# A change to a kernel

A Trainium2 kernel in Tile. Each change is traced through the code before it is run; then its result is given, and at the end why.

## The inputs

From the reference program:

~~~python
D_MODEL = 1024
BATCH = 1
SEQ = 512
DEPTH = 1
N_MEM = 256
EPS = 1e-6
MLSTM_HEADS = 4
MLSTM_HEAD_DIM = D_MODEL // MLSTM_HEADS
MLSTM_DIM = MLSTM_HEADS * MLSTM_HEAD_DIM
MLSTM_CHUNK = 128
CONV_WIDTH = 4
SGU_GROUPS = 8
SGU_GROUP_DIM = D_MODEL // SGU_GROUPS
SGU_DIM = SGU_GROUPS * SGU_GROUP_DIM
SGU_CHUNK = 128
N_BRANCH = 2
IN_WIDTHS = (2 * MLSTM_DIM, MLSTM_DIM, MLSTM_DIM, MLSTM_HEADS, MLSTM_HEADS, SGU_DIM, SGU_DIM, N_BRANCH * D_MODEL)
IN_DIM = sum(IN_WIDTHS)
SPLIT_POINTS = tuple(int(s) for s in np.cumsum(IN_WIDTHS)[:-1])
XATTN_HEADS = 4
XATTN_HEAD_DIM = D_MODEL // XATTN_HEADS
XATTN_DIM = XATTN_HEADS * XATTN_HEAD_DIM
MOE_GROUPS = 4
EXPERTS_PER_GROUP = 8
N_EXPERTS = MOE_GROUPS * EXPERTS_PER_GROUP
MOE_TOPK = 2
EXPERT_FF = D_MODEL // 2
MOE_BLOCK = 128
kernel_name = 'hybrid_mlstm_sgu_xattn_hmoe'
~~~

The reference program's inputs, by name, type and shape:

~~~text
x: float32 [1, 512, 1024]
mem: float32 [1, 256, 1024]
norm_mix_g: float32 [1, 1024]
w_in: float32 [1, 1024, 8200]
b_gate: float32 [1, 2048]
b_if: float32 [1, 8]
conv_w: float32 [1, 4, 2048]
conv_b: float32 [1, 2048]
mh_norm_g: float32 [1, 1024]
sgu_norm_g: float32 [1, 1024]
w_s: float32 [1, 8, 128, 128]
b_s: float32 [1, 8, 128]
w_out: float32 [1, 1024, 1024]
norm_x_g: float32 [1, 1024]
norm_mem_g: float32 [1, 1024]
w_xq: float32 [1, 1024, 1024]
w_xkv: float32 [1, 1024, 2048]
w_xo: float32 [1, 1024, 1024]
norm_moe_g: float32 [1, 1024]
w_rg: float32 [1, 1024, 4]
b_rg: float32 [1, 4]
w_re: float32 [1, 1024, 32]
b_re: float32 [1, 32]
w1: float32 [1, 32, 1024, 512]
w3: float32 [1, 32, 1024, 512]
w2: float32 [1, 32, 512, 1024]
norm_f_g: float32 [1024]
~~~

## The kernel

This version passes the check below. Parts that the changes do not touch are left out, as marked.

~~~python
from collections import deque
from contextlib import ExitStack
import numpy as np
import concourse.bass as bass
import concourse.tile as tile
from concourse import mybir
from concourse._compat import with_exitstack
import concourse._compat as _compat
def _warn_once_fixed(msg, *args, **kwargs):
    pass
_compat.warn_once_per_call_stack = _warn_once_fixed
_compat.log.warn_once_per_call_stack = _warn_once_fixed
try:
    import concourse.bass as _b
    _b.log.warn_once_per_call_stack = _warn_once_fixed
except Exception:
    pass
F32 = mybir.dt.float32
F32R = mybir.dt.float32r
BF = mybir.dt.bfloat16
I32 = mybir.dt.int32
AF = mybir.ActivationFunctionType
OP = mybir.AluOpType
AX = mybir.AxisListType
P = 128
D = 1024
S = 512
T = S // P
NMEM = 256
TM = NMEM // P
H = 4
DH = 256
EPS = 1e-6
NE = 32
FF = 512
CAP = 64
BIG = 1e30
SLOT = 2048
NSLOT = 18
LATE = 15
NAMES = {}
@with_exitstack
def trunk(ctx: ExitStack, tc: tile.TileContext, a: dict, out: bass.AP, dbg=None):
    nc = tc.nc
    PE, DV, AC, PO = nc.tensor, nc.vector, nc.scalar, nc.gpsimd
    cst = ctx.enter_context(tc.tile_pool(name="cst", bufs=1))
    big = ctx.enter_context(tc.tile_pool(name="big", bufs=1))
    psp = ctx.enter_context(tc.tile_pool(name="psp", bufs=1, space=bass.MemoryType.PSUM))
    ctx.enter_context(tc.manual_schedule())
    def dump(name, ap):
        if dbg is not None and name in dbg:
            nc.sync.dma_start(dbg[name], ap)
    def view(pool, shape, dt, name, tag, bufs, width):
        free = shape[1:]
        NAMES.setdefault(tag, set()).add(name)
        n = int(np.prod(free))
        t = pool.tile([P, n], dt, name=name, tag=tag, bufs=bufs, padded_shape=[P, width])[0:shape[0]]
        if len(free) == 2:
            t = t.rearrange("p (a b) -> p a b", b=free[1])
        elif len(free) == 3:
            t = t.rearrange("p (a b c) -> p a b c", b=free[1], c=free[2])
        return t
    def slot(shape, dt=F32, name="m8"):
        return view(big, shape, dt, name, "m8", NSLOT, SLOT * (2 if dt == BF else 1))
    def k4(shape, dt=F32, name="k4"):
        return view(big, shape, dt, name, "k4", 5, 1028)
    def k2(shape, dt=F32, name="k2"):
        return view(big, shape, dt, name, "k2", 9, (S + 3) * (2 if dt == BF else 1))
    def sm(shape, dt=F32, name="sm"):
        return view(big, shape, dt, name, "sm", 24, 16)
    def md(shape, dt=F32, name="md"):
        return view(big, shape, dt, name, "md", 5, 128)
    def bank(shape, dt=F32, name="ps"):
        return view(psp, shape, dt, name, "ps", 8, 512)
    def rows(w, r0, n, c0, nc_):
        return w[r0:r0 + n, c0:c0 + nc_].rearrange("(k p) c -> p k c", p=P)
    w_in, w_out, w_xq, w_xkv, w_xo = (a[n][0] for n in ("w_in", "w_out", "w_xq", "w_xkv", "w_xo"))
    x_sb = cst.tile([P, T, D], F32, name="x_sb")
    xr = a["x"][0].rearrange("(t p) d -> p t d", p=P)
    def load_x(t):
        nc.sync.dma_start(x_sb[:, t], xr[:, t])
    load_x(0)
    def bcast(v, n, tl):
        nc.gpsimd.dma_start(tl, bass.AP(tensor=v.tensor, offset=v.offset, ap=[[0, P], [1, n]]))
    def gain(name, src, eng=None):
        g = k4([P, D], name=name)
        (eng or nc.gpsimd).dma_start(g, bass.AP(tensor=src.tensor, offset=src.offset, ap=[[0, P], [1, D]]))
        return g
    g_mix = gain("g_mix", a["norm_mix_g"], nc.scalar)
    ident = cst.tile([P, P], F32, name="ident")
    PO.memset(ident, 0.0)
    PO.affine_select(ident, ident, pattern=[[-1, P]], base=0, channel_multiplier=1,
                     compare_op=OP.not_equal, fill=1.0)
    mhalf = cst.tile([P, 16], F32, name="mhalf")
    PO.memset(mhalf, -0.5)
    class Stream:
        def __init__(self, items):
            self.items, self.raw, self.cut = items, {}, {}
        def load(self, i):
            if i < len(self.items) and i not in self.raw:
                w, r0, c0 = self.items[i]
                t = slot([P, 4, 512], name="raw")
                nc.sync.dma_start(t, rows(w, r0, 512, c0, 512))
                self.raw[i] = t
        def split(self, i):
            if i < len(self.items) and i not in self.cut:
                self.load(i)
                raw = self.raw[i]
                hi = slot([P, 4, 512], F32R, name="whi")
                lo = slot([P, 4, 512], F32R, name="wlo")
                for q in range(2):
                    s = slice(2 * q, 2 * q + 2)
                    AC.copy(hi[:, s], raw[:, s])
                    DV.tensor_sub(lo[:, s], raw[:, s], hi[:, s].bitcast(F32))
                self.cut[i] = (hi, lo)
        def at(self, i):
            self.split(i)
            return self.cut[i]
        def ahead(self, i):
            self.split(i + 1)
            self.load(i + 2)
            self.load(i + 3)
    Q0, V0, O0, I0, U0, SV0, G0 = 0, 2048, 3072, 4096, 4104, 5128, 6152
    order = []
    def blk(w, c0):
        order.extend([(w, 0, c0), (w, 512, c0)])
    for hb in range(2):
        c = hb * 512
        for c0 in (V0, Q0, Q0 + 1024, O0, G0):
            blk(w_in, c0 + c)
    for c0 in (SV0, SV0 + 512):
        blk(w_in, c0)
    for hb in range(2):
        blk(w_in, U0 + hb * 512)
# ... lines 135 to 145 left out
    ws = Stream(order)
    pos = [0]
    def nxt():
        r = ws.at(pos[0])
        pos[0] += 1
        return r
    def ahead():
        ws.ahead(pos[0] - 1)
    side = deque()
    def pump(n=1):
        while n > 0 and side:
            try:
                next(side[0])
                n -= 1
            except StopIteration:
                side.popleft()
    def drain():
        pump(10 ** 6)
    def rstd_of(ssq, n, width, r=None):
        m = sm([P, n], name="ms")
        DV.tensor_scalar(m, ssq, 1.0 / width, EPS, op0=OP.mult, op1=OP.add)
        if r is None:
            r = sm([P, n], name="rs")
        PO.tensor_tensor(r, m, mhalf[:, :n], op=OP.pow)
        return r
    def norm_tok(src, g, dst):
        ssq = sm([P, 1], name="ssq")
        AC.activation(dst, src, AF.Square, accum_out=ssq)
        r = rstd_of(ssq, 1, D)
        DV.scalar_tensor_tensor(dst, src, r, g, op0=OP.mult, op1=OP.mult)
    def transposed(src, hi, lo, t):
        ps = bank([P, 4, P], name="pT")
        for k in range(4):
            PE.transpose(ps[:, k], src[:, k * P:(k + 1) * P], ident)
        ts = slice(t * P, (t + 1) * P)
        AC.copy(hi[:, :, ts], ps)
        DV.tensor_sub(lo[:, :, ts], ps, hi[:, :, ts].bitcast(F32))
    def xparts(n=S):
        return ([slot([P, 4, n], F32R, name=f"xh{i}") for i in range(2)],
                [slot([P, 4, n], F32R, name=f"xl{i}") for i in range(2)])
    def turn(xs, parts, t):
        for i in range(2):
            transposed(xs[:, i * 512:(i + 1) * 512], parts[0][i], parts[1][i], t)
    def norms(n, src, g, parts):
        xs = {}
        for t in range(n + 2):
            if t >= 2:
                turn(xs.pop(t - 2), parts, t - 2)
            if t < n:
                xs[t] = k4([P, D], name="xs")
                norm_tok(src(t), g, xs[t])
            yield
    def three(ps, lh, ll, rh, rl, first, last):
        PE.matmul(ps, lh, rh, start=first, stop=False)
        PE.matmul(ps, ll, rh, start=False, stop=False)
        PE.matmul(ps, lh, rl, start=False, stop=last)
    def tok_unit(ps, parts, kh, w, t, first, last, mid=None):
        hi, lo = w
        ts = slice(t * P, (t + 1) * P)
        for k in range(4):
            if k == 2 and mid:
                mid(t)
            three(ps, parts[0][kh][:, k, ts], parts[1][kh][:, k, ts], hi[:, k], lo[:, k],
                  first and k == 0, last and k == 3)
# ... lines 210 to 224 left out
    def block_T(parts, evac, pumps=1, n=S):
        ps = {}
        for kh in range(2):
            hi, lo = nxt()
            ahead()
            for m in range(4):
# ... lines 231 to 233 left out
                for k in range(4):
                    first, last = kh == 0 and k == 0, kh == 1 and k == 3
                    xh, xl = parts[0][kh][:, k], parts[1][kh][:, k]
                    PE.matmul(ps[m], hi[:, k, ms], xh, start=first, stop=False)
                    PE.matmul(ps[m], hi[:, k, ms], xl, start=False, stop=False)
                    PE.matmul(ps[m], lo[:, k, ms], xh, start=False, stop=last)
                if kh == 1:
                    evac(m, ps[m])
                pump(pumps)
    ws.load(0)
    load_x(1)
    ws.load(1)
    load_x(2)
    load_x(3)
    xn = xparts()
    x0 = {}
    def norm0(t):
        x0[t] = k4([P, D], name="xs")
        norm_tok(x_sb[:, t], g_mix, x0[t])
    vrow = md([96, P], name="vrow")
    nc.sync.dma_start(vrow[0:64], a["conv_w"][0].rearrange("j (c p) -> (j c) p", p=P))
    nc.sync.dma_start(vrow[64:80], a["conv_b"][0].rearrange("(c p) -> c p", p=P))
    nc.sync.dma_start(vrow[80:88], a["b_s"][0])
    nc.sync.dma_start(vrow[88:96], a["norm_moe_g"][0].rearrange("(c p) -> c p", p=P))
    vec = cst.tile([P, 96], F32, name="vec")
    wif = cst.tile([P, 8, 8], F32, name="wif")
    nc.sync.dma_start(wif, w_in[:, I0:I0 + 8].rearrange("(k p) c -> p k c", p=P))
    bif = cst.tile([64, 1], F32, name="bif")
    b_if = a["b_if"]
    nc.sync.dma_start(bif[0:4], b_if[0, 0:4].rearrange("(h o) -> h o", o=1))
    nc.sync.dma_start(bif[32:36], b_if[0, 4:8].rearrange("(h o) -> h o", o=1))
    norm0(0)
    turn(x0[0], xn, 0)
    ws.split(0)
    norm0(1)
    maskbig = md([P, P], name="maskbig")
    PO.memset(maskbig, 0.0)
    PO.affine_select(maskbig, maskbig, pattern=[[1, P]], base=0, channel_multiplier=-1,
                     compare_op=OP.is_ge, fill=BIG)
    sel_ = k2([4, 4, P], name="sel_")
    PO.memset(sel_, 1.0)
    PO.affine_select(sel_, sel_, pattern=[[-1, 4], [0, P]], base=0, channel_multiplier=1,
                     compare_op=OP.is_equal, fill=0.0)
    sel = k2([4, 4, P], F32R, name="sel")
    ones_r = md([4, P], name="ones_r")
    PO.memset(ones_r, 1.0)
    def pre0(t):
        if t + 2 < T:
            norm0(t + 2)
        if t + 1 < T:
            turn(x0[t + 1], xn, t + 1)
    vt = {}
    qk = {}
    og = {}
    ya = {}
    g_mh = None
    def v_block(hb):
        for hh in range(2):
            vt[2 * hb + hh] = k4([P, T, DH + 1], name="v")
            PO.memset(vt[2 * hb + hh][:, :, DH:DH + 1], 1.0)
        def evac(t, ps):
            for hh in range(2):
                AC.copy(vt[2 * hb + hh][:, t, 0:DH], ps[:, hh * DH:(hh + 1) * DH])
        block_tok(xn, evac, pre=pre0 if hb == 0 else None)
    def qk_block(hb, which):
        dst = slot([P, 4, S], name="qk")
        qk[which, hb] = dst
        def evac(m, ps):
            cb = which * 8 + hb * 4 + m
            xp = k2([P, S + 3], name="xp")
            PO.memset(xp[:, 0:3], 0.0)
            AC.copy(xp[:, 3:], ps)
            acc = k2([P, S], name="cacc")
            AC.activation(acc, ps, AF.Identity, bias=vec[:, 64 + cb:65 + cb],
# ... lines 308 to 313 left out
        def silu(m):
            if m >= 0:
                AC.activation(dst[:, m], accs[m], AF.Silu)
# ... lines 317 to 319 left out
    def if_block():
# ... lines 321 to 341 left out
        AC.activation(e, e, AF.Exp, scale=-1.0)
        AC.activation(e, e, AF.Ln, bias=1.0)
        DV.scalar_tensor_tensor(f, f, 0.0, e, op0=OP.min, op1=OP.subtract)
        yield
        lf = k2([4, S], name="glf")
        AC.copy(lf, f)
        b = k2([4, S], name="gb")
        for j in range(T):
            js = slice(j * P, (j + 1) * P)
            DV.tensor_tensor_scan(b[:, js], ones_r, lf[:, js], 0.0, op0=OP.mult, op1=OP.add)
        ap = gi
        DV.tensor_sub(ap, ap, b)
        mx = k2([4, S], name="mx")
        mt = lf
        for j in range(T):
            js = slice(j * P, (j + 1) * P)
            ini = 0.0 if j == 0 else mt[:, j * P - 1:j * P]
            DV.tensor_tensor_scan(mx[:, js], ap[:, js], ap[:, js], ini, op0=OP.max, op1=OP.max)
            DV.tensor_add(mt[:, js], b[:, js], mx[:, js])
        yield
        off = k4([4, 6, P], name="off")
        n = 0
        srcs = {}
        for i in range(T):
            cur = ap[:, i * P:(i + 1) * P]
            srcs[i, i] = cur
            for j in range(i + 1, T):
                DV.tensor_scalar(off[:, n], cur, b[:, j * P - 1:j * P], None, op0=OP.add)
                cur = off[:, n]
                srcs[i, j] = cur
                n += 1
        yield
        yield
        pc = bank([P, 14, 4], name="pcol")
        for n, kk in enumerate(sorted(srcs)):
            PE.transpose(pc[:, n], srcs[kk], ident[0:4, 0:4])
        for j in range(T):
            PE.transpose(pc[:, 10 + j], mt[:, j * P:(j + 1) * P], ident[0:4, 0:4])
        cols = cst.tile([P, 14, 4], F32, name="cols")
        AC.copy(cols[:, 0:10], pc[:, 0:10])
        AC.activation(cols[:, 10:14], pc[:, 10:14], AF.Exp, scale=-1.0)
        idx = {kk: n for n, kk in enumerate(sorted(srcs))}
        AC.copy(sel, sel_)
        mxh, mxl = k2([4, S], F32R, name="mxh"), k2([4, S], F32R, name="mxl")
        AC.copy(mxh, mx)
        DV.tensor_sub(mxl, mx, mxh.bitcast(F32))
        gates["g"] = (mxh, mxl, cols, idx)
    gates = {}
    def mlstm(hb):
        mxh, mxl, cols, idx = gates["g"]
        hns = slot([P, T, 512], name="ya")
        ya[hb] = hns
        yield
        for hh in range(2):
            h = 2 * hb + hh
            q, k = qk[0, hb], qk[1, hb]
            mb = bank([P, S], name="mb")
            PE.matmul(mb, sel[:, h], mxh, start=True, stop=False)
            PE.matmul(mb, sel[:, h], mxl, start=False, stop=True)
            st = {}
            for i in range(T):
                n = (T - i) * P
                ps = bank([P, S], name="sc")[:, 0:n]
                for c in range(2):
                    PE.matmul(ps, k[:, 2 * hh + c, i * P:(i + 1) * P], q[:, 2 * hh + c, i * P:],
                              start=c == 0, stop=c == 1)
                de = k2([P, S], name="de")
                dg = md([P, P], name="dg")
                DV.tensor_tensor(dg, mb[:, i * P:(i + 1) * P], maskbig, op=OP.add)
                for j in range(i, T):
                    AC.activation(de[:, (j - i) * P:(j - i + 1) * P],
                                  dg if j == i else mb[:, j * P:(j + 1) * P], AF.Exp, scale=-1.0,
                                  bias=cols[:, idx[i, j], h:h + 1])
                st[i] = k2([P, n], name="st")
                DV.scalar_tensor_tensor(st[i], ps, DH ** -0.5, de[:, 0:n], op0=OP.mult, op1=OP.mult)
                yield
            for j in range(T):
                ps = bank([P, S], name="pv")
                for i in range(j + 1):
                    PE.matmul(ps[:, 0:DH + 1], st[i][:, (j - i) * P:(j - i + 1) * P],
# ... lines 422 to 436 left out
    def o_block(hb):
        og[hb] = slot([P, T, 512], name="og")
        def evac(t, ps):
            AC.activation(og[hb][:, t], ps, AF.Sigmoid)
        block_tok(xn, evac)
    def gate_evac(c0, use):
        bg = k2([P, 512], name="bg")
        bcast(a["b_gate"][0, c0:c0 + 512], 512, bg)
        def evac(t, ps):
            z = k2([P, 512], name="gz")
            DV.tensor_tensor(z, ps, bg, op=OP.add)
            AC.activation(z, z, AF.Sigmoid)
            use(t, z)
        return evac
    def gated(hb):
        for t in range(T):
            DV.tensor_mul(ya[hb][:, t], ya[hb][:, t], og[hb][:, t])
            yield
# ... lines 455 to 458 left out
        PO.affine_select(wsn, wsn, pattern=[[0, 8], [-1, P]], base=0, channel_multiplier=1,
                         compare_op=OP.is_ge, fill=0.0)
        sgw["t"] = slot([P, 8, P], name="wsT")
        for _ in range(4):
# ... lines 463 to 484 left out
        def use(t, z, hb=hb):
            DV.tensor_mul(og[hb][:, t], og[hb][:, t], z)
# ... lines 487 to 491 left out
    svq = cst.tile([P, 2, T], F32, name="svq")
    def sv_block(hb):
        sv[hb] = slot([P, T, 512], name="sv")
        def evac(t, ps):
            AC.activation(sv[hb][:, t], ps, AF.Gelu_apprx_tanh)
            sq = k2([P, 512], name="sq")
            AC.activation(sq, sv[hb][:, t], AF.Square, accum_out=svq[:, hb, t:t + 1])
        block_tok(xn, evac)
# ... lines 500 to 510 left out
    def u_block(hb):
        ub[hb] = slot([P, T, 512], name="ub")
        def evac(t, ps):
            AC.activation(ub[hb][:, t], ps, AF.Gelu_apprx_tanh)
        block_tok(xn, evac)
    def mix(hb):
        for gl in range(4):
            g = hb * 4 + gl
            gs = slice(gl * P, (gl + 1) * P)
            ps = bank([P, T, P], name="mixp")
            PE.matmul(ps, sgw["t"][:, g], sv[hb][:, :, gs], start=True, stop=True)
            DV.scalar_tensor_tensor(ub[hb][:, :, gs], ps, vec[:, 80 + g:81 + g], ub[hb][:, :, gs],
                                    op0=OP.add, op1=OP.mult)
            yield
    yT = ([], [])
    def turn_y(hb):
        for i in range(2):
            yT[i].append(slot([P, 4, S], F32R, name=f"y{'hl'[i]}"))
        for t in range(T):
            transposed(ya[hb][:, t], yT[0][hb], yT[1][hb], t)
            yield
# ... lines 532 to 536 left out
        def use(t, z, hb=hb):
            DV.tensor_mul(z, z, ub[hb][:, t])
            DV.tensor_add(ya[hb][:, t], ya[hb][:, t], z)
        block_tok(xn, gate_evac(D + hb * 512, use))
        drain()
    def half_tok(parts, kh, c, pumps=1):
        w = nxt()
        ahead()
        for t in range(T):
            ps = bank([P, 512], name="acc")
            tok_unit(ps, parts, kh, w, t, True, True)
            xs = x_sb[:, t, c * 512:(c + 1) * 512]
            DV.tensor_add(xs, xs, ps)
            pump(pumps)
# ... lines 551 to 555 left out
    def mem_src(t):
        return mem_sb[t]
# ... lines 558 to 570 left out
    wt = {}
    def half_load(w, r0, nr, name):
        k = nr // P
        t = slot([P, k, 2048 // k], name=name)
        nc.sync.dma_start(t, w(r0, nr))
        return t
    def block_loads(tag, e):
        def of(w):
            if isinstance(e, int):
                return lambda r0, n: w[e, r0:r0 + n].rearrange("(k p) c -> p k c", p=P)
            return lambda r0, n: w[bass.ds(e, 1), r0:r0 + n].rearrange("o (k p) c -> p (o k) c", p=P)
        r = []
        for kh in range(2):
            for n, w in (("1", w1), ("3", w3)):
                r.append(((tag, n, kh), lambda w=w, kh=kh, n=n: half_load(of(w), kh * 512, 512, "we" + n)))
        for kh in range(2):
            r.append(((tag, "2", kh), lambda kh=kh: half_load(of(w2), kh * 256, 256, "we2")))
        return r
# ... lines 589 to 591 left out
    def moe_load(n):
        for _ in range(min(n, len(todo))):
            k, f = todo.popleft()
            wt[k] = f()
# ... lines 596 to 600 left out
        def evac(t, ps, c=c):
            cs = slice(c * 512, (c + 1) * 512)
            AC.copy(vm[0][:, t, cs], ps)
            DV.tensor_sub(vm[1][:, t, cs], ps, vm[0][:, t, cs].bitcast(F32))
        block_tok(mparts, evac, nt=TM)
    for c in range(2):
        def evac(m, ps, c=c):
            kc = 4 * c + m
            AC.copy(kt[0][:, kc], ps)
            DV.tensor_sub(kt[1][:, kc], ps, kt[0][:, kc].bitcast(F32))
# ... lines 611 to 614 left out
    def attn(hb):
# ... lines 616 to 638 left out
        def turn_p(hh, tp):
            if tp == 0:
                pTs[hh] = [k4([P, TM, S], F32R, name="pT_sb") for _ in range(2)]
            pr = prs[hh, tp]
            pt = bank([P, TM, 2, P], name="pT")
            for m in range(TM):
                for tt in range(2):
                    PE.transpose(pt[:, m, tt], pr[:, tt, m * P:(m + 1) * P], ident)
            hi, lo = (x[:, :, tp * 256:(tp + 1) * 256] for x in pTs[hh])
            pt = pt.rearrange("p m a b -> p m (a b)")
            AC.copy(hi, pt)
            DV.tensor_sub(lo, pt, hi.bitcast(F32))
        def pv(hh, eb):
            h = 2 * hb + hh
            ps = bank([P, S], name="po")
            for m in range(TM):
                es = slice(h * DH + eb * P, h * DH + (eb + 1) * P)
                three(ps, vm[0][:, m, es], vm[1][:, m, es], pTs[hh][0][:, m], pTs[hh][1][:, m],
                      m == 0, m == TM - 1)
            kk = 2 * hh + eb
            AC.copy(oT[0][hb][:, kk], ps)
            DV.tensor_sub(oT[1][hb][:, kk], ps, oT[0][hb][:, kk].bitcast(F32))
        for f, hh, i in ((score, 0, 0), (score, 0, 1), (score, 1, 0), (turn_p, 0, 0), (score, 1, 1),
                         (turn_p, 0, 1), (turn_p, 1, 0), (pv, 0, 0), (turn_p, 1, 1), (pv, 0, 1),
                         (pv, 1, 0), (pv, 1, 1)):
            f(hh, i)
            yield
    for hb in range(2):
        qx[hb] = [slot([P, 4, S], F32R, name=f"qx{i}") for i in range(2)]
        def evac(m, ps, hb=hb):
            AC.copy(qx[hb][0][:, m], ps)
            DV.tensor_sub(qx[hb][1][:, m], ps, qx[hb][0][:, m].bitcast(F32))
        block_T(xq_in, evac, pumps=2)
# ... lines 672 to 674 left out
    half_tok(oT, 0, 1, pumps=2)
    drain()
    moe_load(5)
    wr = k2([P, 8, 36], name="wr")
    nc.gpsimd.dma_start(wr[:, :, 0:4], a["w_rg"][0].rearrange("(k p) c -> p k c", p=P))
    nc.gpsimd.dma_start(wr[:, :, 4:36], a["w_re"][0].rearrange("(k p) c -> p k c", p=P))
    br = cst.tile([P, 36], F32, name="br")
    bcast(a["b_rg"][0], 4, br[:, 0:4])
    bcast(a["b_re"][0], 32, br[:, 4:36])
    io8 = cst.tile([P, 8], F32, name="io8")
    PO.iota(io8, pattern=[[1, 8]], base=-8, channel_multiplier=0, allow_small_or_imprecise_dtypes=True)
    io64 = cst.tile([P, CAP], F32, name="io64")
    PO.iota(io64, pattern=[[1, CAP]], base=0, channel_multiplier=0, allow_small_or_imprecise_dtypes=True)
    io7 = cst.tile([P, 7], F32, name="io7")
    PO.iota(io7, pattern=[[CAP, 7]], base=CAP, channel_multiplier=0, allow_small_or_imprecise_dtypes=True)
    io32 = cst.tile([P, NE], F32, name="io32")
    PO.iota(io32, pattern=[[1, NE]], base=0, channel_multiplier=0, allow_small_or_imprecise_dtypes=True)
    tri = cst.tile([P, P], BF, name="tri")
    PO.memset(tri, 1.0)
    PO.affine_select(tri, tri, pattern=[[1, P]], base=0, channel_multiplier=-1, compare_op=OP.is_gt, fill=0.0)
    identb = cst.tile([P, P], BF, name="identb")
    AC.copy(identb, ident)
    onesb = cst.tile([P, P], BF, name="onesb")
    PO.memset(onesb, 1.0)
    g_col = vec[:, 88:96]
    DV.tensor_tensor(wr, wr, g_col[:, :, None].to_broadcast([P, 8, 36]), op=OP.mult)
    lg = cst.tile([P, T, 36], F32, name="lg")
    ssq2 = cst.tile([P, T, 2], F32, name="ssq2")
    rr = cst.tile([P, T], F32, name="rr")
    rr3 = cst.tile([P, T, 3], BF, name="rr3")
    x3 = [slot([P, T, D], BF, name=f"x3{i}") for i in range(3)]
    xT, xd = {}, {}
    def r_half(t, i):
        cs = slice(i * 512, (i + 1) * 512)
        ps = bank([P, 4, P], name="pT")
        for k in range(4):
            PE.transpose(ps[:, k], x_sb[:, t, (4 * i + k) * P:(4 * i + k + 1) * P], ident)
        sq = k2([P, 512], name="sq")
        AC.activation(sq, x_sb[:, t, cs], AF.Square, accum_out=ssq2[:, t, i:i + 1])
        xT[t, i] = k2([P, 4, P], name="xT")
        (DV.tensor_copy if (t, i) == (T - 1, 1) else AC.copy)(xT[t, i], ps)
        if i == 1:
            sq_ = sm([P, 1], name="sq2")
            DV.tensor_add(sq_, ssq2[:, t, 0:1], ssq2[:, t, 1:2])
            rstd_of(sq_, 1, D, rr[:, t:t + 1])
    pl = {}
    def r_logits(t, i):
        if i == 0:
            pl[t] = bank([P, 36], name="pl")
        for k in range(4):
            PE.matmul(pl[t], xT[t, i][:, k], wr[:, 4 * i + k], start=i == 0 and k == 0, stop=i == 1 and k == 3)
        if i == 1:
            DV.scalar_tensor_tensor(lg[:, t], pl[t], rr[:, t:t + 1], br, op0=OP.mult, op1=OP.add)
    def r_parts0(t, i):
        cs = slice(i * 512, (i + 1) * 512)
        AC.copy(x3[0][:, t, cs], x_sb[:, t, cs])
        xd[t, i] = k2([P, 512], name="xd")
        (PO if i == 1 and t >= 1 else DV).tensor_tensor(xd[t, i], x_sb[:, t, cs], x3[0][:, t, cs],
                                                           op=OP.subtract)
    def r_parts1(t, i):
        cs = slice(i * 512, (i + 1) * 512)
        AC.copy(x3[1][:, t, cs], xd[t, i])
        PO.tensor_tensor(x3[2][:, t, cs], xd[t, i], x3[1][:, t, cs], op=OP.subtract)
    def routing(i):
        yield
        for t in range(T - 1):
            r_half(t, i)
            if t >= 1:
                if i == 1 and t == 1:
                    r_logits(0, 0)
                    r_logits(0, 1)
                r_parts0(t - 1, i)
                if t >= 2:
                    r_parts1(t - 2, i)
            if i == 0 or t < T - 2:
                yield
        if i == 0:
            r_half(T - 1, i)
            r_logits(2, 0)
            r_logits(3, 0)
        else:
            r_logits(1, 0)
            r_half(T - 1, i)
# ... lines 758 to 764 left out
        r_parts1(T - 1, i)
    side.append(routing(0))
    half_tok(oT, 1, 0)
    moe_load(NSLOT - 12)
    side.append(routing(1))
    half_tok(oT, 1, 1)
    drain()
    moe_load(4)
    dump("x2", x_sb)
    dump("lg", lg)
    def b2(ap, shape):
        return ap.to_broadcast(shape)
    def first_max(v, n, nm):
        m = sm([P, T, 1], name="mx" + nm)
        DV.tensor_reduce(m, v, axis=AX.X, op=OP.max)
        eq = md([P, T, n], name="eq" + nm)
        DV.tensor_tensor(eq, v, b2(m, [P, T, n]), op=OP.is_equal)
        io = io8[:, None, 0:n].to_broadcast([P, T, n])
        DV.tensor_tensor(eq, eq, io, op=OP.mult)
        ix = sm([P, T, 1], name="ix" + nm)
        DV.tensor_reduce(ix, eq, axis=AX.X, op=OP.min)
        oh = md([P, T, n], name="oh" + nm)
        DV.tensor_tensor(oh, io, b2(ix, [P, T, n]), op=OP.is_equal)
        return m, oh
    gl, el = lg[:, :, 0:4], lg[:, :, 4:36]
    gm, goh = first_max(gl, 4, "g")
    em = md([P, T, 4, 8], name="em")
    DV.tensor_tensor(em, el.rearrange("p t (g e) -> p t g e", g=4),
                     goh[:, :, :, None].to_broadcast([P, T, 4, 8]), op=OP.mult)
    eg = md([P, T, 8], name="eg")
    DV.tensor_reduce(eg, em.rearrange("p t g e -> p t e g"), axis=AX.X, op=OP.add)
    m1, oh1 = first_max(eg, 8, "1")
    eg2 = md([P, T, 8], name="eg2")
    DV.scalar_tensor_tensor(eg2, oh1, -3e38, eg, op0=OP.mult, op1=OP.add)
    m2, oh2 = first_max(eg2, 8, "2")
    def spread(dst, src):
        DV.tensor_tensor(dst.rearrange("p t (g e) -> p t g e", g=4),
                         goh[:, :, :, None].to_broadcast([P, T, 4, 8]),
                         src[:, :, None, :].to_broadcast([P, T, 4, 8]), op=OP.mult)
    ch = md([P, T, 8], name="ch")
    DV.tensor_add(ch, oh1, oh2)
    A = cst.tile([P, T, NE], BF, name="A")
    spread(A, ch)
    pp = bank([P, 5, NE], name="pp")
    for t in range(T + 1):
        for s in range(min(t + 1, T)):
            PE.matmul(pp[:, t], tri if s == t else onesb, A[:, s], start=s == 0,
                      stop=s == min(t, T - 1))
    off_ = md([P, T, NE], name="offm")
    DV.tensor_scalar(off_, A, 4096.0, -4096.0, op0=OP.mult, op1=OP.add)
    posm = cst.tile([P, T, NE], F32, name="posm")
    DV.tensor_tensor(posm, pp[:, 0:T], off_, op=OP.add)
    dump("posm", posm)
    def gating():
        ge = md([P, T, 4], name="gexp")
        DV.tensor_tensor(ge, gl, b2(gm, [P, T, 4]), op=OP.subtract)
        AC.activation(ge, ge, AF.Exp)
        gs = sm([P, T, 1], name="gsum")
        DV.tensor_reduce(gs, ge, axis=AX.X, op=OP.add)
        dd = sm([P, T, 1], name="dd")
        DV.tensor_sub(dd, m2, m1)
        AC.activation(dd, dd, AF.Exp)
        den = sm([P, T, 1], name="den")
        DV.scalar_tensor_tensor(den, dd, 1.0, gs, op0=OP.add, op1=OP.mult)
        g1 = sm([P, T, 1], name="g1")
# ... lines 830 to 833 left out
        DV.tensor_tensor(gt8, oh1, b2(g1, [P, T, 8]), op=OP.mult)
        gt8b = md([P, T, 8], name="gt8b")
        DV.tensor_tensor(gt8b, oh2, b2(g2, [P, T, 8]), op=OP.mult)
# ... lines 837 to 854 left out
        DV.tensor_reduce(nxr, nx, axis=AX.X, op=OP.add)
        DV.tensor_copy(flag, nxr)
        one = md([P, NE], name="one")
        DV.tensor_scalar(one, io32, float(LATE), None, op0=OP.is_ge)
        DV.tensor_sub(nxr, nxr, one)
        DV.tensor_scalar(nxr, nxr, 0.0, None, op0=OP.max)
        DV.memset(one, 1.0)
        DV.tensor_tensor_scan(cume, one, nxr, 0.0, op0=OP.mult, op1=OP.add)
    g3 = cst.tile([P, T, NE, 3], BF, name="g3")
    cume = cst.tile([P, NE], F32, name="cume")
    flag = cst.tile([P, NE], I32, name="flag")
    def over(j, name):
        le = md([P, NE], name="le")
        DV.tensor_scalar(le, cume, j, None, op0=OP.is_le)
        ej = sm([P, 1], name="ej")
        DV.tensor_reduce(ej, le, axis=AX.X, op=OP.add)
        DV.tensor_tensor(le, le, cume, op=OP.mult)
        b = sm([P, 1], name="bj")
        DV.tensor_reduce(b, le, axis=AX.X, op=OP.max)
# ... lines 874 to 879 left out
        DV.tensor_scalar(oe, io32, ej, None, op0=OP.is_equal)
        ei = cst.tile([P, 1], I32, name="ei" + name)
# ... lines 882 to 884 left out
        cur = cst.tile([P, T, 1], F32, name="cur" + name)
        DV.tensor_reduce(cur, pr, axis=AX.X, op=OP.add)
        DV.tensor_scalar(cur, cur, b, None, op0=OP.add)
        gg = cst.tile([P, T, 1, 3], BF, name="gov" + name)
# ... lines 889 to 894 left out
        return ei, cur, gg
    def onehot(oh, i, ps_):
        DV.tensor_tensor(oh[:, :, i], io64[:, None, :].to_broadcast([P, T, CAP]),
                         ps_.to_broadcast([P, T, CAP]), op=OP.is_equal)
    def gather(oh, i, n, xg, h, ps=None):
        if ps is None:
            ps = bank([P, 4, n * CAP], name="pg")
        for k in range(4):
            kk = 4 * h + k
            for t in range(T):
                for q in range(3):
                    PE.matmul(ps[:, k], x3[q][:, t, kk * P:(kk + 1) * P],
                              oh[:, t, i:i + n].rearrange("p n c -> p (n c)"),
                              start=t == 0 and q == 0, stop=t == T - 1 and q == 2)
        DV.tensor_tensor(xg[:, 4 * h:4 * h + 4, i * CAP:(i + n) * CAP], ps,
                         g_col[:, 4 * h:4 * h + 4, None].to_broadcast([P, 4, n * CAP]), op=OP.mult)
    def gates_of(oh, gs_, pg=None):
        n = len(gs_)
        if pg is None:
            pg = bank([P, n, 3], name="pgate")
        for i, g in enumerate(gs_):
            for t in range(T):
                PE.matmul(pg[0:64, i], oh[:, t, i], rr3[:, t], start=t == 0, stop=t == T - 1)
                PE.matmul(pg[64:128, i], oh[:, t, i], g(t), start=t == 0, stop=t == T - 1)
        gc = sm([P, n], name="gc")
        DV.tensor_reduce(gc, pg, axis=AX.X, op=OP.add)
        return gc
    def slots_T(oh, n):
        pt = bank([P, T, P], BF, name="pOT")
        for t in range(T):
            PE.transpose(pt[0:n * CAP, t], oh[:, t].rearrange("p n c -> p (n c)"), identb)
        oT_ = k2([P, T, P], F32R, name="ohT")
        AC.copy(oT_[0:n * CAP], pt[0:n * CAP])
        return oT_
    def up(w, xg, par, loads=0, ps=None):
        if ps is None:
            ps = bank([P, FF], name="h13")
        xs_ = slice(par * CAP, (par + 1) * CAP)
        for k in range(8):
            for i, n in enumerate("13"):
                PE.matmul(ps[i * 64:(i + 1) * 64], xg[:, k, xs_], w[n, k // 4][:, k % 4],
                          start=k == 0, stop=k == 7)
            if k % 4 == 3:
                moe_load(loads)
        return ps
    def act(ps, gc):
        si = k2([P, FF], name="si")
        AC.activation(si[64:128], ps[0:64], AF.Silu, scale=gc[0:64])
        hh = k2([P, FF], name="hh")
        DV.scalar_tensor_tensor(hh[64:128], ps[64:128], gc[64:128], si[64:128], op0=OP.mult, op1=OP.mult)
        return hh
    def turn_h(hh, pt=None):
        if pt is None:
            pt = bank([P, 4, 64], name="phT")
        for f in range(4):
            PE.transpose(pt[:, f], hh[64:128, f * P:(f + 1) * P], ident[64:128, 64:128])
        hT = k2([P, 4, 64], name="hT")
        AC.copy(hT, pt)
        return hT
    def down(w, hT, po=None):
        if po is None:
            po = bank([P, 512], name="po")
        for f in range(4):
            for dh in range(2):
                PE.matmul(po[dh * 64:(dh + 1) * 64], hT[:, f], w["2", f // 2][:, f % 2, dh * 512:(dh + 1) * 512],
                          start=f == 0, stop=f == 3)
        return po
    def parts(po, o_h, o_l, par):
        for dh in range(2):
            d_, s_ = slice(par * 64, par * 64 + 64), slice(dh * 64, dh * 64 + 64)
            AC.copy(o_h[dh][d_], po[s_])
            DV.tensor_sub(o_l[dh][d_], po[s_], o_h[dh][d_].bitcast(F32))
    def combine(oT_, o_h, o_l, n, ts=range(T)):
        r = slice(0, n * CAP)
        for t in ts:
            for dh in range(2):
                cs = slice(dh * 512, (dh + 1) * 512)
                ps = bank([P, 512], name="pc")
                PE.matmul(ps, oT_[r, t], o_h[dh][r], start=True, stop=False)
                PE.matmul(ps, oT_[r, t], o_l[dh][r], start=False, stop=True)
                DV.tensor_add(x_sb[:, t, cs], x_sb[:, t, cs], ps)
    def halves(f, name):
        t = f([P, 2, 512], F32R, name=name)
        return [t[:, 0], t[:, 1]]
    def block(w, pos_, gate_):
        pa, pb = bank([P, 512], name="pa"), bank([P, 512], name="pb")
        oh = k2([P, T, 1, CAP], BF, name="oh")
        onehot(oh, 0, pos_)
        xg = k2([P, 8, CAP], name="xg1")
        for h in range(2):
            gather(oh, 0, 1, xg, h, pa[:, 0:4 * CAP].rearrange("p (k c) -> p k c", k=4))
        gc = gates_of(oh, [gate_], pb[:, 0:3].rearrange("p (n q) -> p n q", n=1))
        oT_ = slots_T(oh, 1)
        hh = act(up(w, xg, 0, ps=pa), gc[:, 0:1])
        po = down(w, turn_h(hh, pb[:, 0:4 * CAP].rearrange("p (k c) -> p k c", k=4)), pa)
        o_h, o_l = halves(k4, "o_h"), halves(k4, "o_l")
        parts(po, o_h, o_l, 0)
        for t in range(T):
            for dh in range(2):
                cs = slice(dh * 512, (dh + 1) * 512)
                ps = (pb, pa)[dh]
                PE.matmul(ps, oT_[0:64, t], o_h[dh][0:64], start=True, stop=False)
                PE.matmul(ps, oT_[0:64, t], o_l[dh][0:64], start=False, stop=True)
                DV.tensor_add(x_sb[:, t, cs], x_sb[:, t, cs], ps)
    def of_expert(e):
        return {k[1:]: v for k, v in wt.items() if k[0] == e}
    def asked(e):
        return nc.values_load(flag[0:1, e:e + 1], min_val=0, max_val=7)
    def again(e, w, r):
        with tc.If(r > 0):
            pos2 = sm([P, T, 1], name="pos2")
            DV.tensor_scalar(pos2, posm[:, :, e:e + 1], -float(CAP), None, op0=OP.add)
            block(w, pos2, lambda t: g3[:, t, e])
    def left():
        total = cst.tile([P, 1], I32, name="total")
        DV.tensor_copy(total, cume[:, NE - 1:NE])
        more = nc.values_load(total[0:1, 0:1], min_val=0, max_val=NE)
        with tc.If(more > 0):
            jt = cst.tile([P, 1], F32, name="jt")
            PO.memset(jt, 0.0)
            with tc.For_i(0, more):
                ei1, cur1, gov1 = over(jt, "1")
                ov1 = nc.values_load(ei1[0:1, 0:1], engines=[mybir.EngineType.SP], min_val=0, max_val=NE - 1)
                w = {k[1:]: f() for k, f in block_loads("x", ov1)}
                block(w, cur1, lambda t: gov1[:, t, 0])
                DV.tensor_scalar(jt, jt, 1.0, None, op0=OP.add)
    oh = k2([P, T, 2, CAP], BF, name="oh")
    onehot(oh, 0, posm[:, :, 0:1])
    xg = k4([P, 8, 2 * CAP], name="xg")
    for h in range(2):
        gather(oh, 0, 1, xg, h)
    onehot(oh, 1, posm[:, :, 1:2])
    gating()
    gc = None
    late = None
    NB = NE // 2
    for p in range(NB):
        for par in range(2):
            e = 2 * p + par
            w = of_expert(e)
            ps = up(w, xg, par, 2 if e < LATE else 0)
            if gc is None:
                gc = gates_of(oh, [lambda t, e=e: g3[:, t, e] for e in (0, 1)])
                for h in range(2):
                    gather(oh, 1, 1, xg, h)
            hh = act(ps, gc[:, par:par + 1])
            if par == 0:
                if late:
                    combine(*late, ts=(0, 1))
                hT = turn_h(hh)
                oT_ = slots_T(oh, 2)
                if late:
                    combine(*late, ts=(2, 3))
                if p + 1 < NB:
                    ohn = k2([P, T, 2, CAP], BF, name="oh")
                    for i in range(2):
                        onehot(ohn, i, posm[:, :, e + 2 + i:e + 3 + i])
            elif p + 1 < NB:
                xgn = k4([P, 8, 2 * CAP], name="xg")
                gather(ohn, 0, 2, xgn, 0)
                hT = turn_h(hh)
                gcn = gates_of(ohn, [lambda t, f=f: g3[:, t, f] for f in (e + 1, e + 2)])
                gather(ohn, 0, 2, xgn, 1)
            else:
                again(e, w, asked(e))
                left()
                hT = turn_h(hh)
            inner = LATE <= e < NE - 1
            if inner:
                r = asked(e)
            po = down(w, hT)
            if inner:
                again(e, w, r)
            if par == 0:
                o_h = halves(k4, "o_h")
                o_l = halves(k4, "o_l")
            parts(po, o_h, o_l, par)
            if e < LATE:
                moe_load(2)
            elif inner:
                moe_load(6)
        late = (oT_, o_h, o_l, 2)
        if p + 1 < NB:
            oh, xg, gc = ohn, xgn, gcn
        if p == NB - 2:
            g_f = gain("g_f", a["norm_f_g"])
    of = out[0].rearrange("(t p) d -> p t d", p=P)
    ys, sl, rl = {}, {}, {}
    def l_square(t):
        ys[t] = k4([P, D], name="yo")
        sl[t] = sm([P, 1], name="ssq")
        AC.activation(ys[t], x_sb[:, t], AF.Square, accum_out=sl[t])
    def l_scale(t, cs, split):
        y = ys[t][:, cs]
        if split:
            AC.activation(y, x_sb[:, t, cs], AF.Copy, scale=rl[t])
            PO.tensor_tensor(y, y, g_f[:, cs], op=OP.mult)
        else:
            DV.scalar_tensor_tensor(y, x_sb[:, t, cs], rl[t], g_f[:, cs], op0=OP.mult, op1=OP.mult)
        nc.sync.dma_start(of[:, t, cs], y)
    for t in range(T):
        combine(*late, ts=(t,))
        if t >= 1:
            rl[t - 1] = rstd_of(sl[t - 1], 1, D)
        l_square(t)
        if t >= 2:
            l_scale(t - 2, slice(0, D), False)
    dump("x3", x_sb)
    rl[T - 1] = rstd_of(sl[T - 1], 1, D)
    l_scale(T - 2, slice(0, D), False)
    l_scale(T - 1, slice(512, D), True)
    l_scale(T - 1, slice(0, 512), False)
_INS = ['x', 'mem', 'norm_mix_g', 'w_in', 'b_gate', 'b_if', 'conv_w', 'conv_b', 'mh_norm_g', 'sgu_norm_g',
        'w_s', 'b_s', 'w_out', 'norm_x_g', 'norm_mem_g', 'w_xq', 'w_xkv', 'w_xo', 'norm_moe_g', 'w_rg', 'b_rg',
        'w_re', 'b_re', 'w1', 'w3', 'w2', 'norm_f_g']
def kernel(**inputs):
    import concourse.bacc as _bacc
    from concourse.bass_utils import run_bass_kernel_spmd as _run
    nc = _bacc.Bacc("TRN2", target_bir_lowering=False, num_devices=1)
    arrays, args = {}, {}
    for name in _INS:
        v = np.ascontiguousarray(inputs[name])
        arrays[f"in_{name}"] = v
        args[name] = nc.dram_tensor(f"in_{name}", v.shape, mybir.dt.from_np(v.dtype), kind="ExternalInput").ap()
    o = nc.dram_tensor("out_0", (1, S, D), F32, kind="ExternalOutput").ap()
# ... lines 1120 to 1124 left out
~~~

## The check

Each version is built for the chip and then run in the instruction-level simulator with its race detector on. The run must end, and the outputs must be finite and agree with the reference within bounds. A version can fail by a data race, a semaphore race, a deadlock, NaN or inf, wrong values, a read of memory that it has not written, or a refusal by the build. The simulator fills memory that was never written with NaN and refuses most reads of bytes that still belong to an earlier tile. Tile gives a tile its slot at its first write; tiles of one tag take their slots in the order in which the code first writes them, while other ready work may be reordered; a deadlock over slots is found when the kernel is built. The race detector takes semaphore waits and drains, with what follows from them, as order. Queue order serves between TensorE's matmuls and transposes, except in the row-tile case below; on another engine it does not order a compute instruction's write after an earlier compute instruction's read, whatever the distance. It also counts as data races, when nothing orders them, two engines on one PSUM bank and 32-partition quadrant, reads included; two matmuls from different row tiles of one tiling mode into one bank and quadrant; and two Pool instructions in which different Q7 cores both read or both write the same 16 partitions, the cores being counted from each operand's start partition. A wait on an engine's compute instruction covers its earlier compute instructions. Most reads of SBUF or PSUM bytes last written under another tensor's name are refused, padding included.

## Change 1, to the kernel above

~~~diff
--- before.py
+++ after.py
@@ -38,6 +38,8 @@
 SLOT = 2048
 NSLOT = 18
 LATE = 15
+EA = 2
+YY = 5
 NAMES = {}
 @with_exitstack
 def trunk(ctx: ExitStack, tc: tile.TileContext, a: dict, out: bass.AP, dbg=None):
@@ -93,6 +95,17 @@
                      compare_op=OP.not_equal, fill=1.0)
     mhalf = cst.tile([P, 16], F32, name="mhalf")
     PO.memset(mhalf, -0.5)
+    maskbig = md([P, P], name="maskbig")
+    PO.memset(maskbig, 0.0)
+    PO.affine_select(maskbig, maskbig, pattern=[[1, P]], base=0, channel_multiplier=-1,
+                     compare_op=OP.is_ge, fill=BIG)
+    sel_ = k2([4, 4, P], name="sel_")
+    PO.memset(sel_, 1.0)
+    PO.affine_select(sel_, sel_, pattern=[[-1, 4], [0, P]], base=0, channel_multiplier=1,
+                     compare_op=OP.is_equal, fill=0.0)
+    sel = k2([4, 4, P], F32R, name="sel")
+    ones_r = md([4, P], name="ones_r")
+    PO.memset(ones_r, 1.0)
     class Stream:
         def __init__(self, items):
             self.items, self.raw, self.cut = items, {}, {}
@@ -100,19 +113,21 @@
             if i < len(self.items) and i not in self.raw:
                 w, r0, c0 = self.items[i]
                 t = slot([P, 4, 512], name="raw")
-                nc.sync.dma_start(t, rows(w, r0, 512, c0, 512))
+                n = 2 if i == 0 else 4
+                for k in range(0, 4, n):
+                    nc.sync.dma_start(t[:, k:k + n], rows(w, r0 + k * P, n * P, c0, 512))
                 self.raw[i] = t
-        def split(self, i):
-            if i < len(self.items) and i not in self.cut:
+        def split(self, i, qs=range(2)):
+            if i >= len(self.items) or i in self.cut and 0 in qs:
+                return
+            if 0 in qs:
                 self.load(i)
-                raw = self.raw[i]
-                hi = slot([P, 4, 512], F32R, name="whi")
-                lo = slot([P, 4, 512], F32R, name="wlo")
-                for q in range(2):
-                    s = slice(2 * q, 2 * q + 2)
-                    AC.copy(hi[:, s], raw[:, s])
-                    DV.tensor_sub(lo[:, s], raw[:, s], hi[:, s].bitcast(F32))
-                self.cut[i] = (hi, lo)
+                self.cut[i] = [slot([P, 4, 512], F32R, name=n) for n in ("whi", "wlo")]
+            raw, (hi, lo) = self.raw[i], self.cut[i]
+            for q in qs:
+                s = slice(2 * q, 2 * q + 2)
+                AC.copy(hi[:, s], raw[:, s])
+                (PO if i + q == 1 else DV).tensor_tensor(lo[:, s], raw[:, s], hi[:, s].bitcast(F32), op=OP.subtract)
         def at(self, i):
             self.split(i)
             return self.cut[i]
@@ -263,20 +278,10 @@
     nc.sync.dma_start(bif[0:4], b_if[0, 0:4].rearrange("(h o) -> h o", o=1))
     nc.sync.dma_start(bif[32:36], b_if[0, 4:8].rearrange("(h o) -> h o", o=1))
     norm0(0)
+    ws.split(0, (0,))
     turn(x0[0], xn, 0)
-    ws.split(0)
     norm0(1)
-    maskbig = md([P, P], name="maskbig")
-    PO.memset(maskbig, 0.0)
-    PO.affine_select(maskbig, maskbig, pattern=[[1, P]], base=0, channel_multiplier=-1,
-                     compare_op=OP.is_ge, fill=BIG)
-    sel_ = k2([4, 4, P], name="sel_")
-    PO.memset(sel_, 1.0)
-    PO.affine_select(sel_, sel_, pattern=[[-1, 4], [0, P]], base=0, channel_multiplier=1,
-                     compare_op=OP.is_equal, fill=0.0)
-    sel = k2([4, 4, P], F32R, name="sel")
-    ones_r = md([4, P], name="ones_r")
-    PO.memset(ones_r, 1.0)
+    ws.split(0, (1,))
     def pre0(t):
         if t + 2 < T:
             norm0(t + 2)
@@ -370,8 +375,8 @@
                 cur = off[:, n]
                 srcs[i, j] = cur
                 n += 1
-        yield
-        yield
+        for _ in range(YY):
+            yield
         pc = bank([P, 14, 4], name="pcol")
         for n, kk in enumerate(sorted(srcs)):
             PE.transpose(pc[:, n], srcs[kk], ident[0:4, 0:4])
@@ -391,7 +396,6 @@
         mxh, mxl, cols, idx = gates["g"]
         hns = slot([P, T, 512], name="ya")
         ya[hb] = hns
-        yield
         for hh in range(2):
             h = 2 * hb + hh
             q, k = qk[0, hb], qk[1, hb]
@@ -681,8 +685,19 @@
     br = cst.tile([P, 36], F32, name="br")
     bcast(a["b_rg"][0], 4, br[:, 0:4])
     bcast(a["b_re"][0], 32, br[:, 4:36])
-    io8 = cst.tile([P, 8], F32, name="io8")
-    PO.iota(io8, pattern=[[1, 8]], base=-8, channel_multiplier=0, allow_small_or_imprecise_dtypes=True)
+    fm = k2([P, 512], name="fm")
+    lim, ge, at = {}, {}, 0
+    def piece(n):
+        nonlocal at
+        at += T * n
+        return fm[:, at - T * n:at].rearrange("p (t n) -> p t n", n=n)
+    for n in (4, 8):
+        lim[n] = piece(n)
+        PO.memset(lim[n], 3.4e38)
+        PO.memset(lim[n][:, :, 0:1], -3.4e38)
+    for i, n in enumerate((4, 8, 8)):
+        ge[i] = piece(n + 1)
+        PO.memset(ge[i], 0.0)
     io64 = cst.tile([P, CAP], F32, name="io64")
     PO.iota(io64, pattern=[[1, CAP]], base=0, channel_multiplier=0, allow_small_or_imprecise_dtypes=True)
     io7 = cst.tile([P, 7], F32, name="io7")
@@ -698,7 +713,8 @@
     PO.memset(onesb, 1.0)
     g_col = vec[:, 88:96]
     DV.tensor_tensor(wr, wr, g_col[:, :, None].to_broadcast([P, 8, 36]), op=OP.mult)
-    lg = cst.tile([P, T, 36], F32, name="lg")
+    gl = cst.tile([P, T, 4], F32, name="gl")
+    el = cst.tile([P, T, NE], F32, name="el")
     ssq2 = cst.tile([P, T, 2], F32, name="ssq2")
     rr = cst.tile([P, T], F32, name="rr")
     rr3 = cst.tile([P, T, 3], BF, name="rr3")
@@ -724,7 +740,8 @@
         for k in range(4):
             PE.matmul(pl[t], xT[t, i][:, k], wr[:, 4 * i + k], start=i == 0 and k == 0, stop=i == 1 and k == 3)
         if i == 1:
-            DV.scalar_tensor_tensor(lg[:, t], pl[t], rr[:, t:t + 1], br, op0=OP.mult, op1=OP.add)
+            for l, c in ((gl, slice(0, 4)), (el, slice(4, 36))):
+                DV.scalar_tensor_tensor(l[:, t], pl[t][:, c], rr[:, t:t + 1], br[:, c], op0=OP.mult, op1=OP.add)
     def r_parts0(t, i):
         cs = slice(i * 512, (i + 1) * 512)
         AC.copy(x3[0][:, t, cs], x_sb[:, t, cs])
@@ -771,32 +788,27 @@
     drain()
     moe_load(4)
     dump("x2", x_sb)
-    dump("lg", lg)
     def b2(ap, shape):
         return ap.to_broadcast(shape)
-    def first_max(v, n, nm):
-        m = sm([P, T, 1], name="mx" + nm)
-        DV.tensor_reduce(m, v, axis=AX.X, op=OP.max)
-        eq = md([P, T, n], name="eq" + nm)
-        DV.tensor_tensor(eq, v, b2(m, [P, T, n]), op=OP.is_equal)
-        io = io8[:, None, 0:n].to_broadcast([P, T, n])
-        DV.tensor_tensor(eq, eq, io, op=OP.mult)
-        ix = sm([P, T, 1], name="ix" + nm)
-        DV.tensor_reduce(ix, eq, axis=AX.X, op=OP.min)
-        oh = md([P, T, n], name="oh" + nm)
-        DV.tensor_tensor(oh, io, b2(ix, [P, T, n]), op=OP.is_equal)
+    def first_max(v, n, i):
+        run = piece(n)
+        flat = [x.rearrange("p t n -> p (t n)") for x in (run, lim[n], v)]
+        DV.tensor_tensor_scan(*flat, 0.0, op0=OP.min, op1=OP.max)
+        m = run[:, :, n - 1:n]
+        DV.tensor_tensor(ge[i][:, :, 1:n + 1], run, b2(m, [P, T, n]), op=OP.is_equal)
+        oh = piece(n)
+        DV.tensor_sub(oh, ge[i][:, :, 1:n + 1], ge[i][:, :, 0:n])
         return m, oh
-    gl, el = lg[:, :, 0:4], lg[:, :, 4:36]
-    gm, goh = first_max(gl, 4, "g")
+    gm, goh = first_max(gl, 4, 0)
     em = md([P, T, 4, 8], name="em")
     DV.tensor_tensor(em, el.rearrange("p t (g e) -> p t g e", g=4),
                      goh[:, :, :, None].to_broadcast([P, T, 4, 8]), op=OP.mult)
     eg = md([P, T, 8], name="eg")
     DV.tensor_reduce(eg, em.rearrange("p t g e -> p t e g"), axis=AX.X, op=OP.add)
-    m1, oh1 = first_max(eg, 8, "1")
+    m1, oh1 = first_max(eg, 8, 1)
     eg2 = md([P, T, 8], name="eg2")
     DV.scalar_tensor_tensor(eg2, oh1, -3e38, eg, op0=OP.mult, op1=OP.add)
-    m2, oh2 = first_max(eg2, 8, "2")
+    m2, oh2 = first_max(eg2, 8, 2)
     def spread(dst, src):
         DV.tensor_tensor(dst.rearrange("p t (g e) -> p t g e", g=4),
                          goh[:, :, :, None].to_broadcast([P, T, 4, 8]),
@@ -953,17 +965,17 @@
         return hT
     def down(w, hT, po=None):
         if po is None:
-            po = bank([P, 512], name="po")
+            po = [bank([P, 512], name="po") for _ in range(2)]
         for f in range(4):
             for dh in range(2):
-                PE.matmul(po[dh * 64:(dh + 1) * 64], hT[:, f], w["2", f // 2][:, f % 2, dh * 512:(dh + 1) * 512],
+                PE.matmul(po[dh][dh * 64:(dh + 1) * 64], hT[:, f], w["2", f // 2][:, f % 2, dh * 512:(dh + 1) * 512],
                           start=f == 0, stop=f == 3)
         return po
     def parts(po, o_h, o_l, par):
         for dh in range(2):
             d_, s_ = slice(par * 64, par * 64 + 64), slice(dh * 64, dh * 64 + 64)
-            AC.copy(o_h[dh][d_], po[s_])
-            DV.tensor_sub(o_l[dh][d_], po[s_], o_h[dh][d_].bitcast(F32))
+            AC.copy(o_h[dh][d_], po[dh][s_])
+            DV.tensor_sub(o_l[dh][d_], po[dh][s_], o_h[dh][d_].bitcast(F32))
     def combine(oT_, o_h, o_l, n, ts=range(T)):
         r = slice(0, n * CAP)
         for t in ts:
@@ -986,7 +998,7 @@
         gc = gates_of(oh, [gate_], pb[:, 0:3].rearrange("p (n q) -> p n q", n=1))
         oT_ = slots_T(oh, 1)
         hh = act(up(w, xg, 0, ps=pa), gc[:, 0:1])
-        po = down(w, turn_h(hh, pb[:, 0:4 * CAP].rearrange("p (k c) -> p k c", k=4)), pa)
+        po = down(w, turn_h(hh, pb[:, 0:4 * CAP].rearrange("p (k c) -> p k c", k=4)), (pa, pa))
         o_h, o_l = halves(k4, "o_h"), halves(k4, "o_l")
         parts(po, o_h, o_l, 0)
         for t in range(T):
@@ -1066,8 +1078,10 @@
             if inner:
                 again(e, w, r)
             if par == 0:
-                o_h = halves(k4, "o_h")
-                o_l = halves(k4, "o_l")
+                if p + 1 < NB:
+                    o_h, o_l = halves(k4, "o_h"), halves(k4, "o_l")
+                else:
+                    o_h, o_l = ([slot([P, 512], F32R, name=n) for _ in range(2)] for n in ("o_hl", "o_ll"))
             parts(po, o_h, o_l, par)
             if e < LATE:
                 moe_load(2)
@@ -1084,26 +1098,29 @@
         ys[t] = k4([P, D], name="yo")
         sl[t] = sm([P, 1], name="ssq")
         AC.activation(ys[t], x_sb[:, t], AF.Square, accum_out=sl[t])
-    def l_scale(t, cs, split):
+    def l_scale(t, cs, eng=DV):
         y = ys[t][:, cs]
-        if split:
+        if eng is AC:
             AC.activation(y, x_sb[:, t, cs], AF.Copy, scale=rl[t])
             PO.tensor_tensor(y, y, g_f[:, cs], op=OP.mult)
         else:
-            DV.scalar_tensor_tensor(y, x_sb[:, t, cs], rl[t], g_f[:, cs], op0=OP.mult, op1=OP.mult)
+            eng.scalar_tensor_tensor(y, x_sb[:, t, cs], rl[t], g_f[:, cs], op0=OP.mult, op1=OP.mult)
         nc.sync.dma_start(of[:, t, cs], y)
+    whole = slice(0, D)
     for t in range(T):
         combine(*late, ts=(t,))
         if t >= 1:
             rl[t - 1] = rstd_of(sl[t - 1], 1, D)
         l_square(t)
-        if t >= 2:
-            l_scale(t - 2, slice(0, D), False)
+        if t == EA:
+            l_scale(0, whole)
     dump("x3", x_sb)
+    for t in range(1 if EA < 4 else 0, T - 2):
+        l_scale(t, whole)
     rl[T - 1] = rstd_of(sl[T - 1], 1, D)
-    l_scale(T - 2, slice(0, D), False)
-    l_scale(T - 1, slice(512, D), True)
-    l_scale(T - 1, slice(0, 512), False)
+    l_scale(T - 2, whole)
+    l_scale(T - 1, slice(512, D), AC)
+    l_scale(T - 1, slice(0, 512))
 _INS = ['x', 'mem', 'norm_mix_g', 'w_in', 'b_gate', 'b_if', 'conv_w', 'conv_b', 'mh_norm_g', 'sgu_norm_g',
         'w_s', 'b_s', 'w_out', 'norm_x_g', 'norm_mem_g', 'w_xq', 'w_xkv', 'w_xo', 'norm_moe_g', 'w_rg', 'b_rg',
         'w_re', 'b_re', 'w1', 'w3', 'w2', 'norm_f_g']
~~~

### Trace

1. Hunks in order.
 - Constants `EA = 2` and `YY = 5` are added.
 - `maskbig`, `sel_`, `sel` and `ones_r` (tags md, k2) are created earlier.
 - `Stream.load` makes two DMAs for item 0. `split` takes `qs`, and the low part goes to Pool where `i + q == 1`.
 - The startup order of `split`, `turn` and `norm0` changes.
 - `if_block` yields five times instead of two at one place. `mlstm` loses its first yield.
 - `io8` goes. A k2 tile `fm` arrives with `piece`, `lim` and `ge`.
 - `lg` becomes `gl` and `el`. `r_logits` writes both.
 - `first_max` uses a scan.
 - `down` and `parts` use two PSUM banks. `block` passes `(pa, pa)`.
 - The last pair's `o_h`, `o_l` move from k4 to four m8 slots.
 - The tail rewrites the `l_scale` calls.

2. Early constants. `md` and `k2` are defined above the new place. `sel` is only named there; `AC.copy(sel, sel_)` writes it first, in `if_block`. The md tiles live at startup are `maskbig`, `ones_r` and `vrow`, three of 5, as the same three were before. Only their first-write order moves. Closed.

3. Item 0's load. k = 0 takes rows 0..255 into `t[:, 0:2]`, and k = 2 takes rows 256..511 into `t[:, 2:4]`. Each view is [128, 2, 512] on both sides. For other items n = 4 and one DMA remains. All four k-chunks are written before `AC.copy` reads them.

4. Does any half of a split get lost? `split(0, (0,))`: 0 is not in `cut`, so `load(0)` returns on the existing raw, `cut[0]` is set, and q = 0 fills chunks 0 and 1. `split(0, (1,))`: the condition `i in self.cut and 0 in qs` is false since 0 is not in (1,), and q = 1 fills chunks 2 and 3. `at(0)` uses `range(2)`, which contains 0, and returns. `split(1)` runs q = 0 on Pool and q = 1 on DVE. A middle item i = 5 runs both on DVE. The last item's `split(i + 1)` stops at `i >= len(self.items)`.

5. Is the Pool subtract legal? Its inputs `raw` and `hi` are in SBUF, viewed as F32, and the output is an SBUF F32R tile. The Trainium skill's GPSIMD page bars PSUM, which no operand here is in, and the elementwise path computes in fp32. All operands start at partition 0, so core k owns the same 16 partitions each time. Tile adds the wait on the scalar copy. The Trainium skill does not say anything against an F32R output from Pool; the subtract is a real producer in the output's dtype. A small residue stays.

6. Startup m8 slots: raw0, raw1, whi, wlo, then four for `xn` make 8 of 18. First-write order changes, but there is no full tag.

7. `if_block` delay. Is `gates["g"]` read before it is set? `pump` works on `side[0]` only and pops at StopIteration, so a `mlstm` queued behind `if_block` starts after its last line. The queueing lines are left out. The tiles held over the extra yields (`ap`, `mx`, `lf`, `sel_` in k2, `off` in k4) are the ones already held over two yields.
 A further k4 first write while `off` waits would matter: `vt` takes 2 for hb = 0, `off` one. `qk_block` writes no k4 in its printed lines. Its two blocks pump 16 times by `pump(pumps)` in `block_T`, if pumps is 1, against about nine yields of `if_block`. The left-out lines decide the exact phase; no fault is printed.

8. `mlstm` without the first yield. `hns` is only named, not written, so it takes no slot there. The k2 tiles held at i = 3 are `sel`, `mxh`, `mxl`, four `st`, one `de`, and with a gate block `bg`: 3 + 4 + 1 + 1 = 9 of 9. `gz` finishes inside each evac before the pump, so it is not held over. Where `xp` and `cacc` meet `st` depends on unseen lines. This stays a possibility, not a finding.

9. `fm` capacity. `lim`: 4·4 + 4·8 = 48. `ge`: 4·5 + 4·9 + 4·9 = 92, at = 140. `first_max` calls: 2·16 + 2·32 + 2·32 = 160, at = 300. The tile has 512 columns. `nonlocal at` binds to the trunk variable; `ge` in `gating` is local to it.

10. k2 room with `fm` held from before routing to `gating`. At `r_half(3, 0)` the live tiles are `wr`, `fm`, `xT` for t = 0..3, one `xd`, one `sq`: 8 of 9. Then `r_logits(2, 0)` and `r_logits(3, 0)` free two. At `r_half(3, 1)`: `wr`, `fm`, `xT` for t = 1, 2, 3, `xd`, `sq`: 7. Before `gating` only `oh` is added, and the expert phase starts after `fm`'s last read. It fits.

11. Scan values. State = max(min(lim, state), v). At column 0 of each t, lim = -3.4e38, so the state becomes v, including at t = 1, 2, 3 after a previous row. At the other columns lim = 3.4e38 keeps the state. The initial 0.0 is cut off at column 0. Values -3e38 + eg in `eg2` stay above -3.4e38. All are finite in fp32.
 Example row 2, 5, 5, 1: run 2, 5, 5, 5; m = 5; comparison 0, 1, 1, 1; shifted 0, 0, 1, 1; difference 0, 1, 0, 0. This is the first maximum, as the old index rule gave.

12. Who writes what the scan reads? `lim` and `ge` column 0 come from Pool memsets to `fm`, by name `fm`. `ge[..., 1:n+1]` is written by `is_equal` before the subtraction. `run` is fully written by the scan. `gl` is written by `r_logits` for each t in columns 0..3, `el` from columns 4..35 of `pl`; widths 4 and 32 match. Flattening `gl`, `eg`, `eg2` merges contiguous dims. `rearrange` directly on a cst tile is also used by `spread(A, ch)`. The slice `m` is [P, T, 1] with step n, and broadcasts in its last dim. `gm`, `m1`, `m2` still live for `gating`, since all pieces are disjoint.

13. Two banks in `down`. dh = 0 writes `po[0][0:64]`, dh = 1 writes `po[1][64:128]`, and `parts` reads exactly `po[dh][s_]`. The unwritten halves are never read. In `block`, both halves lie in `pa`, on quadrants 0-1 and 2-3, so by the PSUM page's zero region the two start flags do not touch each other. ScalarE and VectorE reads of one bank are ordered by Tile within a tensor. At an inner expert two `po` banks are held over `again`, whose block takes `pa`, `pb` and the `pOT` bank of `slots_T`: 5 of 8.

14. m8 at the end. Loads: 15 first, then 15·6 = 90, then six per inner expert; 105 + 14·6 = 189 after e = 28 and 192 after e = 29, so none follows `o_hl`. At e = 30 the live tiles are `x3` 3, expert 31's 6, and 4 new: 13, expert 30 being finished by `again`. In `left()`: 3 + 4 + 2 (w2 of expert 31) + 6 = 15 of 18. Both partition halves are written (par 0, par 1) before `combine(*late)`, and the scratch is 512 columns as read.

15. k4 in the tail: `g_f` and `ys[0..3]` are 5 of 5, with `xg` finished and no `o_h` there now. `l_scale(0)` runs at t = 2 with `rl[0]` from t = 1. Then `range(1, 2)` gives t = 1, then 2, and 3 in two halves. Every row is stored once. `rl[2]` comes at t = 3 and `rl[3]` before its use. The ScalarE branch is the old split branch.

16. Weighing. No printed line leads to a failure. The riskiest new access is the flattened scan with resets, closed by `PO.memset(lim[n][:, :, 0:1], -3.4e38)` and the zero column of `ge`. What remains is a slot deadlock from the shifted yields, hidden in left-out lines, and the Pool F32R write. The forecast is that the version passes.

Verdict before the run: it passes the check (chance of passing: 80 in 100).

### Result

The version passed the check.

## Why change 1 passed

A near version deadlocked:

~~~text
DeadlockException: Deadlock detected!
Tile o_h_12784 (needed by I-12565, BassTileConditionalBlock from kernel.py::1014) is waiting for a slot of tag 'k4' of pool 'big' (bufs=5); only 4 of that tag's slots are held (by g_f_12264, o_h_12543, o_l_12544, xg_11917), but this control-flow block can't start until as many are free as its body uses.
If the tiles on a line above must be live at the same time, raise bufs= for their tag or give some of them another tag.
  line 1123, in kernel: with tile.TileContext(nc) as tc:
~~~

From that version to this one (the hunks that bear on the fault; 16 others are left out):

~~~diff
--- before.py
+++ after.py
@@ -1035,6 +1045,4 @@
             e = 2 * p + par
             w = of_expert(e)
-            if e == NE - 1:
-                left()
             ps = up(w, xg, par, 2 if e < LATE else 0)
             if gc is None:
@@ -1062,4 +1070,5 @@
             else:
                 again(e, w, asked(e))
+                left()
                 hT = turn_h(hh)
             inner = LATE <= e < NE - 1
@@ -1070,6 +1079,8 @@
                 again(e, w, r)
             if par == 0:
-                o_h = halves(k4, "o_h")
-                o_l = halves(k4, "o_l")
+                if p + 1 < NB:
+                    o_h, o_l = halves(k4, "o_h"), halves(k4, "o_l")
+                else:
+                    o_h, o_l = ([slot([P, 512], F32R, name=n) for _ in range(2)] for n in ("o_hl", "o_ll"))
             parts(po, o_h, o_l, par)
             if e < LATE:
~~~

The easiest place to break is tag `k4`, with 5 slots, at the late conditional blocks. The message states the rule: a control-flow block "can't start until as many are free as its body uses". `block` takes two k4 tiles, `o_h` and `o_l`.

In the near version `if e == NE - 1: left()` stood before `up(w, xg, par, ...)`. There `g_f`, the last pair's `o_h` and `o_l`, and `xg` were held, because expert 31's `up` had yet to read `xg`. That leaves 1 slot free of 5 with 2 needed. `xg` could be released only by an `up` that comes after the block, so the build found a cycle. The four holders in the message are these.

In the passing version `left()` follows `up` and `again(e, w, asked(e))`, so `xg` has had its last read. The last pair's parts are `o_hl` and `o_ll`, taken by `slot` from m8. Held at `left()` is `g_f` alone: 1 + 2 = 3 of 5. At `again` for expert 30, `g_f` and `xg` are held: 2 + 2 = 4.

The kernel before the change kept `o_h` and `o_l` in k4, but its `left()` already followed `up`: 3 + 2 = 5, an exact fit. By the count, the later `left()` alone would avoid this deadlock. The m8 move alone was not run.

The trace in hindsight. The forecast was right. Steps 14 and 15 came nearest to the deciding count. Step 14 counted m8 inside `left()`, giving 15 of 18, and step 15 counted k4 only in the tail, "5 of 5". Neither counted k4 at `left()`, where 3 of 5 are needed, or at `again`, where expert 30 needs 4 and an odd inner expert needs all 5 (`o_h`, `o_l`, `xgn` and the body's two, as before the change); so the real risk was passed over, and step 16 named the scan instead.

Steps 7 and 8 rested on left-out lines. The result settles their doubts: the build found no slot deadlock from the five yields or the dropped one. It also settles step 5's doubt for the check, since the Pool write of F32R was accepted. None of this was run on a chip.

To carry over. When a change moves a Tile conditional block, or a tile held across one, count for each tag the tiles still to be read after the block plus the other tiles its body uses, against `bufs`.
